# A change to a kernel

A Trainium2 kernel in Tile for eight cores. Each change is traced through the code before it is run; then its result is given, and at the end why.

## The inputs

From the reference program:

~~~python
D_MODEL = 1024
BATCH = 1
SEQ = 1024
DEPTH = 1
HEAD_DIM = 64
NA_HEADS = 8
NA_WIDTH = NA_HEADS * HEAD_DIM
NA_KR_MAX = 8
NA_KC = 16
GRID_W = 64
WG_HEADS = 8
WG_KV_HEADS = 2
WG_WIDTH = WG_HEADS * HEAD_DIM
WG_KV_WIDTH = WG_KV_HEADS * HEAD_DIM
WINDOW = 128
WG_BLOCK = 128
N_EXPERTS = 16
EC_CAPACITY_FACTOR = 2
D_FF = 2048
IN_SPLITS = (NA_WIDTH, NA_WIDTH, NA_WIDTH, WG_WIDTH, WG_KV_WIDTH, WG_KV_WIDTH, D_MODEL, D_MODEL)
IN_WIDTH = sum(IN_SPLITS)
LN_EPS = 1e-5
DN_ALPHA = (2 * DEPTH) ** 0.25
DN_BETA = (8 * DEPTH) ** -0.25
NEG_INF = -1e30
kernel_name = "hybrid_natten_wgqa_ecmoe_deepnorm"
_drawn_inputs = setup_float32
def setup_float32(seed: int = 0) -> dict:
    key = jax.random.key(0)
    ks = jax.random.split(key, 17)
    f = jnp.float32
    nrm = lambda k, shape, s: jax.random.normal(k, shape, f) * s
    L = DEPTH
    return {
        "x": nrm(ks[0], (BATCH, SEQ, D_MODEL), 1.0),
        "w_in": nrm(ks[1], (L, D_MODEL, IN_WIDTH), D_MODEL ** -0.5),
        "b_in": nrm(ks[2], (L, IN_WIDTH), 0.01),
        "rpb": nrm(ks[3], (L, NA_HEADS, 2 * NA_KR_MAX - 1, 2 * NA_KC - 1), 0.02),
        "sink": nrm(ks[4], (L, WG_HEADS), 0.5),
        "w_branch_a": nrm(ks[5], (L, NA_WIDTH, D_MODEL), DN_BETA * NA_WIDTH ** -0.5),
        "w_branch_b": nrm(ks[6], (L, WG_WIDTH, D_MODEL), DN_BETA * WG_WIDTH ** -0.5),
        "w_out": nrm(ks[7], (L, D_MODEL, D_MODEL), DN_BETA * D_MODEL ** -0.5),
        "ln1_g": 1.0 + nrm(ks[8], (L, D_MODEL), 0.02),
        "ln1_b": nrm(ks[9], (L, D_MODEL), 0.01),
        "w_router": nrm(ks[10], (L, D_MODEL, N_EXPERTS), D_MODEL ** -0.5),
        "w_gate": nrm(ks[11], (L, N_EXPERTS, D_MODEL, D_FF), D_MODEL ** -0.5),
        "w_up": nrm(ks[12], (L, N_EXPERTS, D_MODEL, D_FF), D_MODEL ** -0.5),
        "w_down": nrm(ks[13], (L, N_EXPERTS, D_FF, D_MODEL), DN_BETA * D_FF ** -0.5),
        "ln2_g": 1.0 + nrm(ks[14], (L, D_MODEL), 0.02),
        "ln2_b": nrm(ks[15], (L, D_MODEL), 0.01),
    }
def setup_float32(seed=0):
    import zlib
    import numpy as np
    out = dict(_drawn_inputs(seed))
    spreads = {}
    factors = {'b_in': 8.0,
     'rpb': 43.795,
     'sink': 8.0,
     'ln1_g': 2.751,
     'ln1_b': 5.488,
     'ln2_g': 8.262,
     'ln2_b': 16.474}
    for name, (base, spread) in spreads.items():
        noise = np.random.default_rng([zlib.crc32(name.encode()), seed]).standard_normal(out[name].shape)
        drawn = base * np.exp(spread * noise) if base else spread * noise
        out[name] = __import__('jax').numpy.asarray(drawn.astype(out[name].dtype))
    for name, factor in factors.items():
        out[name] = (out[name] * factor).astype(out[name].dtype)
    return out
def setup_inputs():
    return {k: jnp.asarray(v).astype(jnp.bfloat16) for k, v in setup_float32(0).items()}
~~~

## The kernel

This version passes the check below. Lines that stand in the diff are not repeated here, as marked.

~~~python
import numpy as np
import ml_dtypes
from concourse import mybir
import concourse.bass as bass
from concourse.kernels.custom_comms import mesh
BF = mybir.dt.bfloat16
F32 = mybir.dt.float32
I32 = mybir.dt.int32
Op = mybir.AluOpType
Act = mybir.ActivationFunctionType
X = mybir.AxisListType.X
G8 = [list(range(8))]
NEG = -1e30
ALPHA = 2.0 ** 0.25
KS = [0, 8, 24, 32]
def input_shard_spec():
    A = ("core_a", "core_b", "hbm")
    return {
        "w_gate": (None, A, None, None),
        "w_up": (None, A, None, None),
        "w_down": (None, A, None, None),
# ... lines 22 to 42 stand in the diff
    d = np.abs(s - q).astype(np.float32)
    out = np.zeros((8, 128, 384), np.float32)
    for h in range(8):
        out[h] = np.where(d <= 128, -(2.0 ** -(h + 1)) * d, NEG)
    return out
# ... lines 48 to 56 stand in the diff
    c_idx = nc.inline_tensor((1023 - tok).astype(np.int32).reshape(128, 16), name="c_idx")
# ... lines 58 to 64 stand in the diff
    def close(cm):
        cm.__exit__(None, None, None)
    psum_cm = tc.psum_pool(name="ps", bufs=1)
    ps = psum_cm.__enter__()
    def mm_tile(shape=(128, 512), dt=F32, name="mm"):
        return ps.tile(list(shape), dt, name=name, tag="mm", bufs=4)
    def tr_tile(shape=(128, 1024), dt=BF, name="tr"):
        return ps.tile(list(shape), dt, name=name, tag="tr", bufs=2)
    def acc_tile(shape=(128, 512), dt=F32, name="acc"):
        return ps.tile(list(shape), dt, name=name, tag="acc", bufs=2)
    flip = [0]
    def evac(o, i):
        flip[0] ^= 1
        if flip[0]:
# ... lines 79 to 148 stand in the diff
    for e in range(2):
        for j in range(4):
            for n in ("w_gate", "w_up"):
                pieces.append((e, n, j, ins[n][0, e].rearrange("(k p) f -> p k f", p=128)[:, :, 512 * j:512 * (j + 1)]))
        for j in range(4):
            pieces.append((e, "w_down", j, ins["w_down"][0, e].rearrange("(c p) f -> p c f", p=128)[:, 4 * j:4 * (j + 1), :]))
    W = {}
    def load_piece(i, pool, tag):
        e, n, j, src = pieces[i]
        shp = [128, 8, 512] if n != "w_down" else [128, 4, 1024]
        wt = pool.tile(shp, BF, name=f"w{i}", tag=tag)
        h = shp[1] // 2
# ... lines 161 to 276 stand in the diff
        load_piece(i, R2, f"s{i}")
    mixT = B.tile([128, 8, 128], BF, name="mixT")
    for c4 in range(2):
        pa, pb = mm_tile(), mm_tile()
        for c in range(4):
            cc = c4 * 4 + c
            for h in range(8):
                nc.tensor.matmul(pa[:, c * 128:(c + 1) * 128], wab[0:64, h, cc * 128:(cc + 1) * 128], rec[0:64, h, :],
# ... lines 285 to 324 stand in the diff
    nm = B.tile([128, 1], F32, name="nm")
    nc.vector.tensor_reduce(nm[:], pl[:, 0:16], X, Op.max, negate=True)
    aff = B.tile([128, 16], F32, name="aff")
    rsum = B.tile([128, 1], F32, name="rsum")
    nc.scalar.activation(aff[:], pl[:, 0:16], Act.Exp, bias=nm[:], scale=1.0, accum_out=rsum[:])
    rinv = B.tile([128, 1], F32, name="rinv")
    nc.vector.reciprocal(rinv[:], rsum[:])
    nc.vector.tensor_scalar(aff[:], aff[:], rinv[:], None, Op.mult)
    af = P.tile([128, 8, 2], F32, name="af")
    mesh.tile_mesh_alltoall_device(tc, af[:], aff[:].rearrange("p (s f) -> p s f", s=8), replica_groups=G8)
    close(cmB)
    cmL, L = open_pool(name="late", side="right", bufs=1, reuse_waits="tile")
    xall = L.tile([128, 8, 1024], BF, name="xall")
    mesh.tile_mesh_allgather_device(tc, xall[:], x1b[:], "R p f -> S p R f", replica_groups=G8)
    aff16 = af[:].rearrange("p a b -> p (a b)")
    key = P.tile([128, 16], F32, name="key")
    nc.vector.tensor_scalar(key[:], aff16, 1e-30, None, Op.add)
    ki = key[:].bitcast(I32)
    nc.vector.tensor_scalar(ki, ki, -1024, None, Op.bitwise_and)
    nc.vector.tensor_tensor(ki, ki, idx[:], Op.bitwise_or)
    def split3(src, nm):
        a3 = P.tile([128, 3, 16], BF, name=f"a3{nm}")
        r1 = P.tile([128, 16], F32, name=f"r1{nm}")
        r2 = P.tile([128, 16], F32, name=f"r2{nm}")
        nc.vector.tensor_copy(a3[:, 0, :], src)
        nc.vector.tensor_tensor(r1[:], src, a3[:, 0, :], Op.subtract)
        nc.vector.tensor_copy(a3[:, 1, :], r1[:])
        nc.vector.tensor_tensor(r2[:], r1[:], a3[:, 1, :], Op.subtract)
        nc.vector.tensor_copy(a3[:, 2, :], r2[:])
        return a3
    k3 = split3(key[:], "k")
    pt = tr_tile()
# ... lines 357 to 362 stand in the diff
            pm = mm_tile()
            for q in range(4):
                i = (hf * 4 + q) * 2 + e
# ... lines 366 to 388 stand in the diff
                kk = k4 * 4 + k
                for j in range(8):
                    nc.tensor.matmul(pm[:, k * 128:(k + 1) * 128], xall[:, j, kk * 128:(kk + 1) * 128], oh[:, j, e, :],
# ... lines 392 to 399 stand in the diff
            nc.tensor.matmul(pg[:, 0:3], oh[:, j, e, :], g3[:, :, 2 * j + e], start=(j == 0), stop=(j == 7))
        nc.vector.tensor_reduce(gate[:, e:e + 1], pg[:, 0:3], X, Op.add)
        pt = tr_tile()
# ... lines 403 to 409 stand in the diff
    ohA = M.tile([128, 8, 2, 128], BF, name="ohA")
    mesh.tile_mesh_alltoall_device(tc, ohA[:].rearrange("p r e f -> p r (e f)"), ohT[:].rearrange("p r e f -> p r (e f)"),
                                   replica_groups=G8)
# ... lines 413 to 420 stand in the diff
            pg, pu = mm_tile(), mm_tile()
            wg_, wu_ = W[(e, "w_gate", j)], W[(e, "w_up", j)]
            for c in range(4):
                for k in range(8):
                    nc.tensor.matmul(pg[:, c * 128:(c + 1) * 128], wg_[:, k, c * 128:(c + 1) * 128], xinT[:, k, e, :],
                                     start=(k == 0), stop=(k == 7))
            for c in range(4):
                for k in range(8):
                    nc.tensor.matmul(pu[:, c * 128:(c + 1) * 128], wu_[:, k, c * 128:(c + 1) * 128], xinT[:, k, e, :],
                                     start=(k == 0), stop=(k == 7))
            tg = M.tile([128, 512], BF, name="tg", tag="tg", bufs=2)
# ... lines 432 to 459 stand in the diff
~~~

## The check

Each version is built for the chip and then run in the instruction-level simulator with its race detector on. The run must end, and the outputs must be finite and agree with the reference within bounds. A version can fail by a data race, a semaphore race, a deadlock, NaN or inf, wrong values, a read of memory that it has not written, or a refusal by the build. The simulator fills memory that was never written with NaN and refuses most reads of bytes that still belong to an earlier tile. Tile gives a tile its slot at its first write; tiles of one tag take their slots in the order in which the code first writes them, while other ready work may be reordered; a deadlock over slots is found when the kernel is built.

## Change 1, to the kernel above

~~~diff
--- before.py
+++ after.py
@@ -22,21 +22,23 @@
     }
 def _bf(a):
     return np.ascontiguousarray(a).astype(ml_dtypes.bfloat16)
-def _na_mask():
-    m = np.full((128, 8, 12, 32), NEG, np.float32)
-    for h in range(2):
-        for w in range(4):
-            for rr in range(8):
-                for cc in range(16):
-                    r = 8 * h + 7 - rr
-                    c = 16 * w + 15 - cc
-                    r0 = min(max(r - 4, 0), 8)
-                    c0 = min(max(c - 8, 0), 48)
-                    kr = 4 * h + np.arange(12)
-                    kc = KS[w] + np.arange(32)
-                    ok = ((kr >= r0) & (kr < r0 + 8))[:, None] & ((kc >= c0) & (kc < c0 + 16))[None]
-                    m[rr * 16 + cc, h * 4 + w][ok] = 0.0
-    return m.reshape(128, 8 * 384)
+def _na_masks():
+    row = np.full((128, 2, 12), NEG, np.float32)
+    col = np.full((128, 4, 32), NEG, np.float32)
+    for rr in range(8):
+        for cc in range(16):
+            q = rr * 16 + cc
+            for h in range(2):
+                r = 8 * h + 7 - rr
+                r0 = min(max(r - 4, 0), 8)
+                kr = 4 * h + np.arange(12)
+                row[q, h][(kr >= r0) & (kr < r0 + 8)] = 0.0
+            for w in range(4):
+                c = 16 * w + 15 - cc
+                c0 = min(max(c - 8, 0), 48)
+                kc = KS[w] + np.arange(32)
+                col[q, w][(kc >= c0) & (kc < c0 + 16)] = 0.0
+    return np.concatenate([row.reshape(128, 24), col.reshape(128, 128)], 1)
 def _wg_bias():
     q = np.arange(128)[:, None]
     s = np.arange(384)[None] - 128
@@ -48,9 +50,8 @@
 def kernel(tc, ins, outs):
     nc = tc.nc
     out = outs[0]
-    eye = np.eye(128)
-    c_ident = nc.inline_tensor(_bf(np.concatenate([eye, eye[::-1]], 1)), name="c_ident")
-    c_mask = nc.inline_tensor(_bf(_na_mask()), name="c_mask")
+    c_ident = nc.inline_tensor(_bf(np.eye(128)), name="c_ident")
+    c_mask = nc.inline_tensor(_bf(_na_masks()), name="c_mask")
     c_wgb = nc.inline_tensor(_bf(_wg_bias()), name="c_wgb")
     c_iota = nc.inline_tensor(_bf(np.tile(np.arange(128.0)[None], (128, 1))), name="c_iota")
     tok = np.arange(128)[:, None, None] + 128 * np.arange(8)[None, :, None] + np.zeros((1, 1, 2))
@@ -58,7 +59,6 @@
     sel = (np.arange(48)[:, None] % 16 == np.arange(16)[None]).astype(np.float32)
     c_sel = nc.inline_tensor(_bf(sel), name="c_sel")
     rtab_d = nc.dram_tensor("rtab", (24, 64), BF, kind="Internal")
-    pools = []
     def open_pool(**kw):
         cm = tc.sbuf_pool(**kw)
         return cm, cm.__enter__()
@@ -79,70 +79,76 @@
             nc.vector.tensor_copy(o, i)
         else:
             nc.scalar.copy(o, i)
+    fl = lambda a: a.rearrange("p a b -> p (a b)")
     cmP, P = open_pool(name="persist", bufs=1)
     cmR1, R1 = open_pool(name="ring1", bufs=1)
     cmB, B = open_pool(name="poolB", side="right", bufs=1)
     cmA, A = open_pool(name="poolA", bufs=1)
     pid = nc.sync.partition_id()
+    gpid = nc.gpsimd.partition_id()
     xv = ins["x"][0].rearrange("(t p) d -> t p d", p=128)
+    wv = ins["w_in"][0].rearrange("(k p) c -> p k c", p=128)
+    bv = ins["b_in"][0].rearrange("(c o) -> c o", o=1)
+    ident_t = P.tile([128, 128], BF, name="ident")
+    ident = ident_t[:]
+    grow = A.tile([1, 4, 1024], BF, name="grow")
+    rt = A.tile([24, 64], BF, name="rt")
+    nc.gpsimd.memset(rt[:], 0.0)
+    nc.gpsimd.dma_start(out=rt[4:19, 16:47], in_=ins["rpb"][0, bass.ds(gpid, 1)].rearrange("o i j -> (o i) j"))
+    nc.scalar.dma_start(out=ident, in_=c_ident[:, :])
+    for i, n in enumerate(["ln1_g", "ln1_b", "ln2_g", "ln2_b"]):
+        nc.scalar.dma_start(out=grow[:, i, :], in_=ins[n][0:1, :])
     xs = []
+    for t in range(8):
+        xt = A.tile([128, 1024], BF, name=f"x{t}", tag="x", bufs=7)
+        (nc.scalar if t % 2 else nc.sync).dma_start(out=xt[:], in_=xv[t])
+        xs.append(xt)
     wqk = A.tile([128, 8, 384], BF, name="wqk")
-    wv = ins["w_in"][0].rearrange("(k p) c -> p k c", p=128)
-    ident2 = P.tile([128, 256], BF, name="ident2")
-    nc.scalar.dma_start(out=ident2[:], in_=c_ident[:, :])
-    ident, jrev = ident2[:, 0:128], ident2[:, 128:256]
-    for t in range(8):
-        xt = A.tile([128, 1024], BF, name=f"x{t}")
-        (nc.sync if t % 2 else nc.scalar).dma_start(out=xt[:], in_=xv[t])
-        xs.append(xt)
+    wg = A.tile([128, 8, 256], BF, name="wg")
+    bcol = A.tile([128, 3], BF, name="bcol")
+    bgc = A.tile([128, 2], BF, name="bgc")
     kvh = pid // 4
     offs = [pid * 64, pid * 64 + 1536, pid * 64 + 512, kvh * 64 + 2048, pid * 64 + 1024, kvh * 64 + 2176]
     for i, o in enumerate(offs):
         nc.sync.dma_start(out=wqk[:, :, i * 64:(i + 1) * 64], in_=wv[:, :, bass.ds(o, 64)])
-    bcol = A.tile([128, 3], BF, name="bcol")
-    bv = ins["b_in"][0].rearrange("(c o) -> c o", o=1)
-    for i, o in enumerate(offs):
-        nc.sync.dma_start(out=bcol[64 * (i % 2):64 * (i % 2) + 64, i // 2:i // 2 + 1], in_=bv[bass.ds(o, 64), :])
-    rt = A.tile([24, 64], BF, name="rt")
-    nc.vector.memset(rt[:], 0.0)
-    nc.sync.dma_start(out=rt[4:19, 16:47], in_=ins["rpb"][0, bass.ds(pid, 1)].rearrange("o i j -> (o i) j"))
-    nc.sync.dma_start(out=rtab_d[:, :], in_=rt[:])
+    nc.gpsimd.dma_start(out=rtab_d[:, :], in_=rt[:])
     gsk = A.tile([128, 1024], BF, name="gsk")
     for r in range(8):
         src = bass.AP(rtab_d, r * 64, [[1, 16], [1, 1008]])
-        nc.sync.dma_start(out=gsk[r * 16:(r + 1) * 16, 0:1008], in_=src)
-    nmask = A.tile([128, 8, 12, 32], BF, name="nmask")
-    nc.scalar.dma_start(out=nmask[:].rearrange("p a b c -> p (a b c)"), in_=c_mask[:, :])
-    wgb = A.tile([128, 385 + 257], BF, name="wgb")
-    nc.sync.dma_start(out=wgb[:, 0:384], in_=c_wgb[bass.ds(pid, 1)].rearrange("o p k -> (o p) k"))
+        nc.gpsimd.dma_start(out=gsk[r * 16:(r + 1) * 16, 0:1008], in_=src)
+    for i, o in enumerate(offs):
+        nc.sync.dma_start(out=bcol[64 * (i % 2):64 * (i % 2) + 64, i // 2:i // 2 + 1], in_=bv[bass.ds(o, 64), :])
+    for i in range(2):
+        nc.sync.dma_start(out=bgc[:, i:i + 1], in_=bv[bass.ds(pid * 128 + 2304 + 1024 * i, 128), :])
+    nmask = A.tile([128, 152], BF, name="nmask")
+    nc.scalar.dma_start(out=nmask[:], in_=c_mask[:, :])
+    wgb = A.tile([128, 384], BF, name="wgb")
+    nc.sync.dma_start(out=wgb[:], in_=c_wgb[bass.ds(pid, 1)].rearrange("o p k -> (o p) k"))
     skc = A.tile([128, 1], BF, name="skc")
     nc.sync.dma_start(out=skc[:], in_=ins["sink"][0:1, bass.ds(pid, 1)].broadcast_to([128, 1]))
+    for i in range(2):
+        nc.sync.dma_start(out=wg[:, :, i * 128:(i + 1) * 128], in_=wv[:, :, bass.ds(pid * 128 + 2304 + 1024 * i, 128)])
     xo = B.tile([128, 1024], BF, name="xo")
     nc.sync.dma_start(out=xo[:], in_=ins["x"][0, bass.ds(pid * 128, 128), :])
-    wgt = B.tile([128, 8, 2048], BF, name="wgt")
+    wab = B.tile([128, 8, 1024], BF, name="wab")
+    for k in range(0, 8, 4):
+        nc.sync.dma_start(out=wab[0:64, k:k + 4], in_=ins["w_branch_a"][0].rearrange("(h p) d -> p h d", p=64)[:, k:k + 4])
+        nc.sync.dma_start(out=wab[64:128, k:k + 4], in_=ins["w_branch_b"][0].rearrange("(h p) d -> p h d", p=64)[:, k:k + 4])
+    wo = B.tile([128, 8, 1024], BF, name="wo")
     for k in range(0, 8, 2):
-        nc.sync.dma_start(out=wgt[:, k:k + 2, :], in_=wv[:, k:k + 2, 2304:4352])
-    wab = B.tile([128, 8, 1024], BF, name="wab")
-    nc.sync.dma_start(out=wab[0:64], in_=ins["w_branch_a"][0].rearrange("(h p) d -> p h d", p=64))
-    nc.sync.dma_start(out=wab[64:128], in_=ins["w_branch_b"][0].rearrange("(h p) d -> p h d", p=64))
-    wo = B.tile([128, 8, 1024], BF, name="wo")
-    for k in range(0, 8, 4):
-        nc.sync.dma_start(out=wo[:, k:k + 4, :], in_=ins["w_out"][0].rearrange("(k p) d -> p k d", p=128)[:, k:k + 4, :])
-    brow = B.tile([1, 2048], BF, name="brow")
-    nc.scalar.dma_start(out=brow[:], in_=ins["b_in"][0:1, 2304:4352])
+        nc.sync.dma_start(out=wo[:, k:k + 2, :], in_=ins["w_out"][0].rearrange("(k p) d -> p k d", p=128)[:, k:k + 2, :])
     wr = B.tile([128, 8, 16], BF, name="wr")
-    nc.scalar.dma_start(out=wr[:], in_=ins["w_router"][0].rearrange("(k p) e -> p k e", p=128))
-    gb = P.tile([128, 4, 1024], BF, name="gb")
-    for i, n in enumerate(["ln1_g", "ln1_b", "ln2_g", "ln2_b"]):
-        nc.scalar.dma_start(out=gb[:, i, :], in_=ins[n][0:1, :].broadcast_to([128, 1024]))
+    nc.sync.dma_start(out=wr[:], in_=ins["w_router"][0].rearrange("(k p) e -> p k e", p=128))
     iota = P.tile([128, 128], BF, name="iota")
-    nc.scalar.dma_start(out=iota[:], in_=c_iota[:, :])
+    nc.sync.dma_start(out=iota[:], in_=c_iota[:, :])
     idx = P.tile([128, 16], I32, name="idx")
-    nc.scalar.dma_start(out=idx[:], in_=c_idx[:, :])
+    nc.sync.dma_start(out=idx[:], in_=c_idx[:, :])
     sel48 = P.tile([48, 16], BF, name="sel48")
-    nc.scalar.dma_start(out=sel48[:], in_=c_sel[:, :])
+    nc.sync.dma_start(out=sel48[:], in_=c_sel[:, :])
     ones = P.tile([128, 128], BF, name="ones")
     nc.vector.memset(ones[:], 1.0)
+    mhalfc = P.tile([128, 1], BF, name="mhalfc")
+    nc.vector.memset(mhalfc[:], -0.5)
     mhalf = P.tile([128, 1], F32, name="mhalf")
     nc.vector.memset(mhalf[:], -0.5)
     pieces = []
@@ -161,116 +167,145 @@
         nc.sync.dma_start(out=wt[:, 0:h, :], in_=src[:, 0:h, :])
         nc.sync.dma_start(out=wt[:, h:, :], in_=src[:, h:, :])
         W[(e, n, j)] = wt
-    N1, N2 = 2, 9
+    N1, N2 = 4, 11
     for i in range(N1):
         load_piece(i, R1, f"s{i}")
+    gb = P.tile([128, 4, 1024], BF, name="gb")
+    for i in range(4):
+        for hf in range(2):
+            pm = mm_tile()
+            nc.tensor.matmul(pm[:], ones[0:1, :], grow[0:1, i, hf * 512:(hf + 1) * 512], start=True, stop=True)
+            evac(gb[:, i, hf * 512:(hf + 1) * 512], pm[:])
     bna = A.tile([128, 8, 12, 32], BF, name="bna")
+    g2 = A.tile([128, 2, 12, 48], BF, name="g2")
     gv = gsk[:].rearrange("p (i j) -> p i j", j=64)
-    for t in range(8):
-        h, w = t // 4, t % 4
+    for h in range(2):
         i0 = 4 * (1 - h)
-        j0 = 16 + KS[w] - 16 * w
-        nrow = 12
-        nc.gpsimd.tensor_tensor(bna[:, t], gv[:, i0:i0 + nrow, j0:j0 + 32], nmask[:, t], Op.add)
-    nc.gpsimd.tensor_copy(wgb[:, 384:385], skc[:])
-    nc.gpsimd.tensor_copy(wgb[:, 385:641], wgb[:, 0:256])
-    nc.gpsimd.tensor_copy(wgb[:, 641:642], skc[:])
+        nc.gpsimd.tensor_tensor(g2[:, h, :, 0:48], gv[:, i0:i0 + 12, 0:48],
+                                nmask[:, 12 * h:12 * h + 12].unsqueeze(2).broadcast_to([128, 12, 48]), Op.add)
+        for w in range(4):
+            j0 = 16 + KS[w] - 16 * w
+            eng = nc.gpsimd if w % 2 else nc.vector
+            eng.tensor_tensor(bna[:, 4 * h + w], g2[:, h, :, j0:j0 + 32],
+                              nmask[:, 24 + 32 * w:56 + 32 * w].unsqueeze(1).broadcast_to([128, 12, 32]), Op.add)
+    nsk = A.tile([128, 1], F32, name="nsk")
+    nc.vector.tensor_scalar(nsk[:], skc[:], -1.0, None, Op.mult)
+    SW = [A.tile([128, 385], F32, name=f"sw{i}") for i in range(3)]
+    for i in range(3):
+        nc.vector.tensor_copy(SW[i][:, 0:1], nsk[:])
     xT = A.tile([128, 8, 1024], BF, name="xT")
-    for t in range(8):
-        pt = tr_tile()
-        for k in range(8):
-            nc.tensor.transpose(pt[:, k * 128:(k + 1) * 128], xs[t][:, k * 128:(k + 1) * 128], ident)
-        evac(xT[:, :, t * 128:(t + 1) * 128], pt[:].rearrange("p (k c) -> p k c", k=8))
-    qkv = A.tile([128, 3, 1024], BF, name="qkv")
+    kT_ = A.tile([128, 1024], BF, name="kT_")
+    qwg = A.tile([128, 1024], BF, name="qwg")
+    vwT = A.tile([128, 1024], BF, name="vwT")
+    vnT = A.tile([64, 4, 16, 32], BF, name="vnT")
     qna = A.tile([64, 8, 8, 16], BF, name="qna")
+    vwg = A.tile([128, 8, 64], BF, name="vwg")
+    vna = A.tile([128, 4, 4, 64], BF, name="vna")
     for hf in range(2):
+        for t in range(4 * hf, 4 * hf + 4):
+            pt = tr_tile()
+            for k in range(8):
+                nc.tensor.transpose(pt[:, k * 128:(k + 1) * 128], xs[t][:, k * 128:(k + 1) * 128], ident)
+            evac(xT[:, :, t * 128:(t + 1) * 128], pt[:].rearrange("p (k c) -> p k c", k=8))
+        s = slice(hf * 512, (hf + 1) * 512)
         for g in range(3):
             pm = mm_tile()
             for k in range(8):
-                nc.tensor.matmul(pm[:], wqk[:, k, g * 128:(g + 1) * 128], xT[:, k, hf * 512:(hf + 1) * 512],
-                                 start=(k == 0), stop=(k == 7))
+                nc.tensor.matmul(pm[:], wqk[:, k, g * 128:(g + 1) * 128], xT[:, k, s], start=(k == 0), stop=(k == 7))
             if g == 0:
-                nc.vector.tensor_scalar(qna[:, hf * 4:hf * 4 + 4].rearrange("p w r c -> p r w c"),
-                                        pm[0:64].rearrange("p (r w c) -> p r w c", r=8, w=4),
-                                        bcol[0:64, 0:1], 0.125, Op.add, Op.mult)
-                nc.vector.tensor_scalar(qkv[64:128, 0, hf * 512:(hf + 1) * 512], pm[64:128], bcol[64:128, 0:1], 0.125,
-                                        Op.add, Op.mult)
+                for w in range(4):
+                    nc.vector.tensor_scalar(qna[:, hf * 4 + w, ::-1, ::-1],
+                                            pm[0:64].rearrange("p (r w c) -> p r w c", r=8, w=4)[:, :, w, :],
+                                            bcol[0:64, 0:1], 0.125, Op.add, Op.mult)
+                nc.vector.tensor_scalar(qwg[64:128, s], pm[64:128], bcol[64:128, 0:1], 0.125, Op.add, Op.mult)
+            elif g == 1:
+                nc.scalar.activation(kT_[:, s], pm[:], Act.Identity, bias=bcol[:, 1:2], scale=1.0)
             else:
-                nc.vector.tensor_scalar(qkv[:, g, hf * 512:(hf + 1) * 512], pm[:], bcol[:, g:g + 1], None, Op.add)
-    QT, KT, VT = qkv[:, 0, :], qkv[:, 1, :], qkv[:, 2, :]
-    vwg = A.tile([128, 8, 64], BF, name="vwg")
-    pt = tr_tile()
-    for n in range(8):
-        nc.tensor.transpose(pt[:, n * 64:(n + 1) * 64], VT[64:128, n * 128:(n + 1) * 128], ident[64:128, 64:128])
-    nc.vector.tensor_copy(vwg[:].rearrange("p a b -> p (a b)"), pt[:, 0:512])
-    vna = A.tile([128, 16, 64], BF, name="vna")
-    VTg = VT.rearrange("p (r c) -> p r c", c=64)
-    KTg = KT.rearrange("p (r c) -> p r c", c=64)
-    pt = tr_tile()
-    for g in range(4):
+                nc.vector.tensor_scalar(vwT[64:128, s], pm[64:128], bcol[64:128, 2:3], None, Op.add)
+                pv = pm[0:64].rearrange("p (r c) -> p r c", c=64)
+                for w in range(4):
+                    o_ = vnT[:, w, 8 * hf:8 * hf + 8, :]
+                    i_ = pv[:, :, KS[w]:KS[w] + 32]
+                    if w % 2:
+                        nc.scalar.activation(o_, i_, Act.Identity, bias=bcol[0:64, 2:3], scale=1.0)
+                    else:
+                        nc.vector.tensor_scalar(o_, i_, bcol[0:64, 2:3], None, Op.add)
+        pt = tr_tile()
+        for n in range(4):
+            nc.tensor.transpose(pt[:, n * 64:(n + 1) * 64], vwT[64:128, s][:, n * 128:(n + 1) * 128], ident[64:128, 64:128])
+        pt2 = tr_tile()
         for w in range(4):
-            c = g * 4 + w
-            vst = A.tile([64, 128], BF, name="vst", tag="vst", bufs=4)
-            nc.gpsimd.tensor_copy(vst[:].rearrange("p (a b) -> p a b", a=4), VTg[0:64, 4 * g:4 * g + 4, KS[w]:KS[w] + 32])
-            nc.tensor.transpose(pt[:, c * 64:(c + 1) * 64], vst[:], ident[0:64, 0:64])
-    nc.vector.tensor_copy(vna[:].rearrange("p a b -> p (a b)"), pt[:])
+            for g in range(2):
+                c = 2 * w + g
+                nc.tensor.transpose(pt2[:, c * 64:(c + 1) * 64],
+                                    vnT[:, w, 8 * hf + 4 * g:8 * hf + 4 * g + 4, :].rearrange("p a b -> p (a b)"),
+                                    ident[0:64, 0:64])
+        nc.vector.tensor_copy(fl(vwg[:, 4 * hf:4 * hf + 4]), pt[:, 0:256])
+        nc.scalar.copy(vna[:, :, 2 * hf:2 * hf + 2, :], pt2[:, 0:512].rearrange("p (w g d) -> p w g d", w=4, g=2))
+    KTg = kT_[:].rearrange("p (r c) -> p r c", c=64)
     yT = A.tile([128, 1024], BF, name="yT")
     yTg = yT[:].rearrange("p (r c) -> p r c", c=64)
-    def softmax_pv(S, ncol, nkey, vlist, po, dst):
+    def softmax_pT(S, bias, Sx, nkey, sink):
         negm = A.tile([128, 1], F32, name="negm", tag="negm", bufs=4)
-        nc.vector.tensor_reduce(negm[:], S, X, Op.max, negate=True)
+        o = 1 if sink else 0
+        nc.vector.tensor_tensor_reduce(Sx[:, o:o + nkey], S, bias, -1.0, nsk[:] if sink else 3.0e38, Op.add, Op.min, negm[:])
         pr = A.tile([128, 385], BF, name="pr", tag="pr", bufs=4)
         rs = A.tile([128, 1], F32, name="rs", tag="rs", bufs=4)
-        nc.scalar.activation(pr[:, 0:ncol], S, Act.Exp, bias=negm[:], scale=1.0, accum_out=rs[:])
+        nc.scalar.activation(pr[:, 0:o + nkey], Sx[:, 0:o + nkey], Act.Exp, bias=negm[:], scale=-1.0, accum_out=rs[:])
+        dg = A.tile([128, 128], BF, name="dg", tag="dg", bufs=4)
         ri = A.tile([128, 1], F32, name="ri", tag="ri", bufs=4)
         nc.vector.reciprocal(ri[:], rs[:])
-        nc.vector.tensor_scalar(pr[:, 0:nkey], pr[:, 0:nkey], ri[:], None, Op.mult)
-        ptt = tr_tile()
+        nc.gpsimd.tensor_scalar(dg[:], ident, ri[:], None, Op.mult)
+        ptt = mm_tile()
         for j in range(nkey // 128):
-            nc.tensor.transpose(ptt[:, j * 128:(j + 1) * 128], pr[:, j * 128:(j + 1) * 128], ident)
+            nc.tensor.matmul(ptt[:, j * 128:(j + 1) * 128], pr[:, o + j * 128:o + (j + 1) * 128], dg[:], start=True, stop=True)
         pT = A.tile([128, 384], BF, name="pT", tag="pT", bufs=4)
-        nc.scalar.copy(pT[:, 0:nkey], ptt[:, 0:nkey])
-        acc = acc_tile()
-        for j in range(nkey // 128):
-            nc.tensor.matmul(acc[po:po + 64, 0:128], vlist[j], pT[:, j * 128:(j + 1) * 128],
-                             start=(j == 0), stop=(j == nkey // 128 - 1))
-        nc.vector.tensor_copy(dst, acc[po:po + 64, 0:128] if po else acc[0:64, 0:128].rearrange("p (r c) -> p r c", c=16))
-    for t in range(8):
-        n = t
-        lo, hi = max(n - 1, 0), min(n + 1, 7)
-        nkey = (hi - lo + 1) * 128
-        S = mm_tile()
-        bs = wgb[:, 0:385] if n not in (0, 7) else (wgb[:, 128:385] if n == 0 else wgb[:, 385:642])
-        nc.tensor.matmul(S[:, 0:nkey + 1], ident, bs, start=True, stop=False)
-        nc.tensor.matmul(S[:, 0:nkey], QT[64:128, n * 128:(n + 1) * 128], KT[64:128, lo * 128:lo * 128 + nkey],
-                         start=False, stop=True)
-        softmax_pv(S[:, 0:nkey + 1], nkey + 1, nkey, [vwg[:, b, :] for b in range(lo, hi + 1)], 64,
-                   yT[64:128, n * 128:(n + 1) * 128])
-        h, w = t // 4, t % 4
-        S = mm_tile()
-        nc.tensor.matmul(S[:, 0:384], jrev, bna[:, t].rearrange("p a b -> p (a b)"), start=True, stop=False)
-        nc.tensor.matmul(S[:, 0:384].rearrange("p (a b) -> p a b", b=32), qna[:, t].rearrange("p r c -> p (r c)"),
-                         KTg[0:64, 4 * h:4 * h + 12, KS[w]:KS[w] + 32], start=False, stop=True)
-        softmax_pv(S[:, 0:384], 384, 384, [vna[:, (h + j) * 4 + w, :] for j in range(3)], 0,
-                   yTg[0:64, 8 * h:8 * h + 8, 16 * w:16 * w + 16])
+        evac(pT[:, 0:nkey], ptt[:, 0:nkey])
+        return pT
+    th = A.tile([128, 8, 2, 128], BF, name="th")
+    thR = B.tile([128, 8, 2, 128], BF, name="thR")
+    def gate_block(g, hf):
+        pm = tr_tile((128, 512), F32)
+        for k in range(8):
+            nc.tensor.matmul(pm[:], wg[:, k, g * 128:(g + 1) * 128], xT[:, k, hf * 512:(hf + 1) * 512],
+                             start=(k == 0), stop=(k == 7))
+        nc.scalar.activation(th[:, 4 * hf:4 * hf + 4, g, :], pm[:].rearrange("p (a b) -> p a b", a=4), Act.Tanh,
+                             bias=bgh[:, g:g + 1], scale=0.5)
+    bgh = A.tile([128, 2], F32, name="bgh")
+    nc.vector.tensor_scalar(bgh[:], bgc[:], 0.5, None, Op.mult)
+    for h in range(2):
+        accN, accW = acc_tile(), acc_tile()
+        for w in range(4):
+            n = 4 * h + w
+            lo, hi = max(n - 1, 0), min(n + 1, 7)
+            nkey = (hi - lo + 1) * 128
+            b0 = 128 if n == 0 else 0
+            SN, S = mm_tile(), mm_tile()
+            nc.tensor.matmul(SN[:, 0:384].rearrange("p (a b) -> p a b", b=32), qna[:, n].rearrange("p r c -> p (r c)"),
+                             KTg[0:64, 4 * h:4 * h + 12, KS[w]:KS[w] + 32], start=True, stop=True)
+            nc.tensor.matmul(S[:, 0:nkey], qwg[64:128, n * 128:(n + 1) * 128], kT_[64:128, lo * 128:lo * 128 + nkey],
+                             start=True, stop=True)
+            SNx = A.tile([128, 384], F32, name="snx", tag="snx", bufs=3)
+            pN = softmax_pT(SN[:, 0:384], bna[:, n].rearrange("p a b -> p (a b)"), SNx, 384, False)
+            pW = softmax_pT(S[:, 0:nkey], wgb[:, b0:b0 + nkey], SW[n % 3], nkey, True)
+            for j in range(3):
+                nc.tensor.matmul(accN[0:64, w * 128:(w + 1) * 128], vna[:, w, h + j, :], pN[:, j * 128:(j + 1) * 128],
+                                 start=(j == 0), stop=(j == 2))
+            for j in range(nkey // 128):
+                nc.tensor.matmul(accW[64:128, w * 128:(w + 1) * 128], vwg[:, lo + j, :], pW[:, j * 128:(j + 1) * 128],
+                                 start=(j == 0), stop=(j == nkey // 128 - 1))
+            if w % 2 == 1 and h == 0:
+                gate_block(0, w // 2)
+                gate_block(1, w // 2)
+        for w in range(4):
+            nc.vector.tensor_copy(yTg[0:64, 8 * h:8 * h + 8, 16 * w:16 * w + 16],
+                                  accN[0:64, w * 128:(w + 1) * 128].rearrange("p (r c) -> p r c", c=16)[:, ::-1, ::-1])
+        nc.scalar.copy(yT[64:128, h * 512:(h + 1) * 512], accW[64:128, :])
+        if h == 0:
+            mesh.tile_mesh_alltoall_device(tc, thR[:].rearrange("p r g f -> p r (g f)"),
+                                           th[:].rearrange("p r g f -> p r (g f)"), replica_groups=G8)
     rec = B.tile([128, 8, 128], BF, name="rec")
     mesh.tile_mesh_alltoall_device(tc, rec[:], yT[:].rearrange("p (s f) -> p s f", s=8), replica_groups=G8)
-    xoT = B.tile([128, 8, 128], BF, name="xoT")
-    pt = tr_tile()
-    for k in range(8):
-        nc.tensor.transpose(pt[:, k * 128:(k + 1) * 128], xo[:, k * 128:(k + 1) * 128], ident)
-    nc.vector.tensor_copy(xoT[:].rearrange("p a b -> p (a b)"), pt[:])
-    th = B.tile([128, 16, 128], BF, name="th")
-    for c4 in range(4):
-        pm = mm_tile()
-        for c in range(4):
-            cc = c4 * 4 + c
-            for k in range(8):
-                nc.tensor.matmul(pm[:, c * 128:(c + 1) * 128], wgt[:, k, cc * 128:(cc + 1) * 128], xoT[:, k, :],
-                                 start=(k == 0), stop=False)
-            nc.tensor.matmul(pm[:, c * 128:(c + 1) * 128], brow[0:1, cc * 128:(cc + 1) * 128], ones[0:1, :],
-                             start=False, stop=True)
-        nc.scalar.activation(th[:, c4 * 4:c4 * 4 + 4, :].rearrange("p a b -> p (a b)"), pm[:], Act.Tanh, scale=0.5)
     close(cmA)
     cmR2, R2 = open_pool(name="ring2", bufs=1, reuse_waits="tile")
     for i in range(N1, N1 + N2):
@@ -285,40 +320,43 @@
                                  start=(h == 0), stop=(h == 7))
                 nc.tensor.matmul(pb[:, c * 128:(c + 1) * 128], wab[64:128, h, cc * 128:(cc + 1) * 128], rec[64:128, h, :],
                                  start=(h == 0), stop=(h == 7))
-        ta = B.tile([128, 512], BF, name="ta", tag="ta", bufs=2)
-        tb = B.tile([128, 512], BF, name="tb", tag="tb", bufs=2)
-        fl = lambda a: a.rearrange("p a b -> p (a b)")
-        nc.vector.scalar_tensor_tensor(ta[:], fl(th[:, c4 * 4:c4 * 4 + 4, :]), 1.0, pa[:], Op.add, Op.mult)
-        nc.vector.scalar_tensor_tensor(tb[:], fl(th[:, 8 + c4 * 4:8 + c4 * 4 + 4, :]), 1.0, pb[:], Op.add, Op.mult)
-        nc.vector.tensor_tensor(fl(mixT[:, c4 * 4:c4 * 4 + 4, :]), ta[:], tb[:], Op.add)
+        ta = B.tile([128, 4, 128], BF, name="ta", tag="ta", bufs=2)
+        tb = B.tile([128, 4, 128], BF, name="tb", tag="tb", bufs=2)
+        v4 = lambda a: a[:].rearrange("p (a b) -> p a b", a=4)
+        nc.vector.scalar_tensor_tensor(ta[:], thR[:, c4 * 4:c4 * 4 + 4, 0, :], 1.0, v4(pa), Op.add, Op.mult)
+        nc.vector.scalar_tensor_tensor(tb[:], thR[:, c4 * 4:c4 * 4 + 4, 1, :], 1.0, v4(pb), Op.add, Op.mult)
+        nc.vector.tensor_tensor(mixT[:, c4 * 4:c4 * 4 + 4, :], ta[:], tb[:], Op.add)
     res = B.tile([128, 1024], F32, name="res")
-    st = B.tile([128, 2, 6], F32, name="st")
-    for hf in range(2):
+    st = B.tile([128, 4, 6], F32, name="st")
+    for hf in range(4):
+        s = slice(hf * 256, (hf + 1) * 256)
         py = acc_tile()
         for k in range(8):
-            nc.tensor.matmul(py[:], mixT[:, k, :], wo[:, k, hf * 512:(hf + 1) * 512], start=(k == 0), stop=(k == 7))
-        nc.vector.scalar_tensor_tensor(res[:, hf * 512:(hf + 1) * 512], xo[:, hf * 512:(hf + 1) * 512], 2.0 * ALPHA, py[:],
-                                       Op.mult, Op.add)
-        nc.vector.bn_stats(st[:, hf, :], res[:, hf * 512:(hf + 1) * 512])
-    def ln(pool, src, stats, eps, gi, dst, nm):
+            nc.tensor.matmul(py[:, 0:256], mixT[:, k, :], wo[:, k, s], start=(k == 0), stop=(k == 7))
+        nc.vector.scalar_tensor_tensor(res[:, s], xo[:, s], 2.0 * ALPHA, py[:, 0:256], Op.mult, Op.add)
+        nc.vector.bn_stats(st[:, hf, :], res[:, s])
+    def ln(pool, src, stats, eps, gi, dst, nm, done=None):
         mv = pool.tile([128, 2], F32, name=f"mv{nm}")
         nc.vector.bn_aggr(mv[:], stats)
         ve = pool.tile([128, 1], F32, name=f"ve{nm}")
         nc.vector.tensor_scalar(ve[:], mv[:, 1:2], eps, None, Op.add)
         rstd = pool.tile([128, 1], F32, name=f"rstd{nm}")
         nc.gpsimd.tensor_tensor(rstd[:], ve[:], mhalf[:], Op.pow)
-        for hf in range(2):
-            s = slice(hf * 512, (hf + 1) * 512)
-            nc.vector.tensor_scalar(src[:, s], src[:, s], mv[:, 0:1], rstd[:], Op.subtract, Op.mult)
-            nc.vector.tensor_tensor(src[:, s], src[:, s], gb[:, gi, s], Op.mult)
-            nc.vector.tensor_tensor(dst[:, s], src[:, s], gb[:, gi + 1, s], Op.add)
+        sl = [slice(0, 512), slice(512, 1024)]
+        for s in sl:
+            nc.vector.scalar_tensor_tensor(src[:, s], src[:, s], mv[:, 0:1], gb[:, gi, s], Op.subtract, Op.mult)
+        for i, s in enumerate(sl):
+            nc.vector.scalar_tensor_tensor(dst(i), src[:, s], rstd[:], gb[:, gi + 1, s], Op.mult, Op.add)
+            if done:
+                done(i)
     x1b = P.tile([128, 1024], BF, name="x1b")
-    ln(B, res, st[:].rearrange("p a b -> p (a b)"), 4e-5, 0, x1b, "1")
+    ln(B, res, fl(st[:]), 4e-5, 0, lambda i: x1b[:, 512 * i:512 * i + 512], "1")
     x1T = B.tile([128, 8, 128], BF, name="x1T")
     pt = tr_tile()
     for k in range(8):
         nc.tensor.transpose(pt[:, k * 128:(k + 1) * 128], x1b[:, k * 128:(k + 1) * 128], ident)
-    nc.vector.tensor_copy(x1T[:].rearrange("p a b -> p (a b)"), pt[:])
+    nc.vector.tensor_copy(fl(x1T[:, 0:4]), pt[:, 0:512])
+    nc.scalar.copy(fl(x1T[:, 4:8]), pt[:, 512:1024])
     pl = acc_tile()
     for k in range(8):
         nc.tensor.matmul(pl[:, 0:16], x1T[:, k, :], wr[:, k, :], start=(k == 0), stop=(k == 7))
@@ -357,6 +395,8 @@
     nc.tensor.transpose(pt[0:48, 0:128], k3[:].rearrange("p a b -> p (a b)"), ident)
     kT = P.tile([48, 128], BF, name="kT")
     nc.vector.tensor_copy(kT[:], pt[0:48, 0:128])
+    nkey = P.tile([128, 16], F32, name="nkey")
+    nc.vector.tensor_scalar(nkey[:], key[:], -1.0, None, Op.mult)
     krow = L.tile([128, 2, 1024], F32, name="krow")
     for e in range(2):
         for hf in range(2):
@@ -366,23 +406,35 @@
                 nc.tensor.matmul(pm[:, q * 128:(q + 1) * 128], sel48[:, i:i + 1].broadcast_to([48, 128]), kT[:],
                                  start=True, stop=True)
             evac(krow[:, e, hf * 512:(hf + 1) * 512], pm[:])
+    ACT_T, POOL_T = (2, 4, 6), (0,)
+    radj = P.tile([128, 8], F32, name="radj")
+    for t in range(8):
+        nc.gpsimd.memset(radj[:, t:t + 1], 64.0 * len(ACT_T) - (0.5 if t in ACT_T else 0.0))
     oh = P.tile([128, 8, 2, 128], BF, name="oh")
+    xinT = P.tile([128, 8, 2, 128], BF, name="xinT")
+    gate = P.tile([128, 2], F32, name="gate")
+    ghalf = P.tile([128, 2], F32, name="ghalf")
+    ohT = P.tile([128, 8, 2, 128], BF, name="ohT")
+    g3 = None
     for e in range(2):
         cs = []
         for t in range(8):
             ct = L.tile([128, 1024], BF, name=f"c{e}_{t}")
-            nc.vector.tensor_scalar(ct[:], krow[:, e, :], key[:, 2 * t + e:2 * t + e + 1], None, Op.is_lt)
+            sc = slice(2 * t + e, 2 * t + e + 1)
+            if t in ACT_T:
+                nc.scalar.activation(ct[:], krow[:, e, :], Act.Sign, bias=nkey[:, sc], scale=1.0)
+            else:
+                (nc.gpsimd if t in POOL_T else nc.vector).tensor_scalar(ct[:], krow[:, e, :], key[:, sc], None, Op.is_lt)
             cs.append(ct)
         pr = acc_tile()
         for j in range(8):
             for t in range(8):
-                nc.tensor.matmul(pr[:, j:j + 1], cs[t][:, j * 128:(j + 1) * 128], ones[:, 0:1], start=(t == 0), stop=(t == 7))
+                nc.tensor.matmul(pr[:, j:j + 1], cs[t][:, j * 128:(j + 1) * 128],
+                                 mhalfc[:] if t in ACT_T else ones[:, 0:1], start=(t == 0), stop=(t == 7))
         rank = P.tile([128, 8], F32, name=f"rank{e}")
-        nc.vector.tensor_copy(rank[:], pr[:, 0:8])
+        nc.vector.tensor_tensor(rank[:], pr[:, 0:8], radj[:], Op.add)
         for j in range(8):
             nc.vector.tensor_scalar(oh[:, j, e, :], iota[:], rank[:, j:j + 1], None, Op.is_equal)
-    xinT = P.tile([128, 8, 2, 128], BF, name="xinT")
-    for e in range(2):
         for k4 in range(2):
             pm = mm_tile()
             for k in range(4):
@@ -392,8 +444,6 @@
                                      start=(j == 0), stop=(j == 7))
             evac(xinT[:, k4 * 4:k4 * 4 + 4, e, :], pm[:].rearrange("p (a b) -> p a b", a=4))
     g3 = split3(aff16, "g")
-    gate = P.tile([128, 2], F32, name="gate")
-    ohT = P.tile([128, 8, 2, 128], BF, name="ohT")
     for e in range(2):
         pg = acc_tile()
         for j in range(8):
@@ -403,7 +453,6 @@
         for j in range(8):
             nc.tensor.transpose(pt[:, j * 128:(j + 1) * 128], oh[:, j, e, :], ident)
         nc.vector.tensor_copy(ohT[:, :, e, :], pt[:].rearrange("p (a b) -> p a b", a=8))
-    ghalf = P.tile([128, 2], F32, name="ghalf")
     nc.vector.tensor_scalar(ghalf[:], gate[:], 0.5, None, Op.mult)
     close(cmL)
     cmM, M = open_pool(name="moe", side="right", bufs=1, reuse_waits="tile")
@@ -413,8 +462,9 @@
     for i in range(N1 + N2, 24):
         s = i % (N1 + N2)
         load_piece(i, R1 if s < N1 else R2, f"s{s}")
-    oe = M.tile([128, 2, 1024], BF, name="oe")
-    oall = [M.tile([128, 8, 1024], BF, name=f"oall{e}") for e in range(2)]
+    oe = M.tile([128, 2, 2, 512], BF, name="oe")
+    oall = {}
+    pc = [None, None]
     for e in range(2):
         hT = M.tile([128, 16, 128], BF, name="hT", tag="hT", bufs=2)
         for j in range(4):
@@ -432,28 +482,34 @@
             nc.scalar.activation(tg[:], pg[:], Act.Tanh, scale=0.5)
             sg = M.tile([128, 512], BF, name="sg", tag="sg", bufs=2)
             nc.vector.scalar_tensor_tensor(sg[:], tg[:], 1.0, pg[:], Op.add, Op.mult)
-            nc.vector.tensor_tensor(hT[:, 4 * j:4 * j + 4, :].rearrange("p a b -> p (a b)"), sg[:], pu[:], Op.mult)
+            nc.vector.tensor_tensor(fl(hT[:, 4 * j:4 * j + 4, :]), sg[:], pu[:], Op.mult)
+        if e == 1:
+            for hf in range(2):
+                pc[hf] = tr_tile((128, 512), F32)
+                for r in range(8):
+                    nc.tensor.matmul(pc[hf][:], ohA[:, r, 0, :], oall[(0, hf)][:, r, :], start=(r == 0), stop=False)
         for hf in range(2):
             po = acc_tile()
             for c in range(16):
                 nc.tensor.matmul(po[:], hT[:, c, :], W[(e, "w_down", c // 4)][:, c % 4, hf * 512:(hf + 1) * 512],
                                  start=(c == 0), stop=(c == 15))
-            nc.scalar.activation(oe[:, e, hf * 512:(hf + 1) * 512], po[:], Act.Copy, scale=ghalf[:, e:e + 1])
-        mesh.tile_mesh_allgather_device(tc, oall[e][:], oe[:, e, :], "R p f -> S p R f", replica_groups=G8)
+            nc.scalar.activation(oe[:, e, hf, :], po[:], Act.Copy, scale=ghalf[:, e:e + 1])
+            oall[(e, hf)] = M.tile([128, 8, 512], BF, name=f"oall{e}{hf}", tag=f"oall{e}{hf}")
+            mesh.tile_mesh_allgather_device(tc, oall[(e, hf)][:], oe[:, e, hf, :], "R p f -> S p R f", replica_groups=G8)
     r2 = M.tile([128, 1024], F32, name="r2")
     st2 = M.tile([128, 2, 6], F32, name="st2")
     for hf in range(2):
         s = slice(hf * 512, (hf + 1) * 512)
-        pc = acc_tile()
-        for e in range(2):
-            for r in range(8):
-                nc.tensor.matmul(pc[:], ohA[:, r, e, :], oall[e][:, r, s], start=(e == 0 and r == 0), stop=(e == 1 and r == 7))
-        nc.vector.scalar_tensor_tensor(r2[:, s], x1b[:, s], ALPHA, pc[:], Op.mult, Op.add)
+        for r in range(8):
+            nc.tensor.matmul(pc[hf][:], ohA[:, r, 1, :], oall[(1, hf)][:, r, :], start=False, stop=(r == 7))
+        nc.vector.scalar_tensor_tensor(r2[:, s], x1b[:, s], ALPHA, pc[hf][:], Op.mult, Op.add)
         nc.vector.bn_stats(st2[:, hf, :], r2[:, s])
-    ob = M.tile([128, 1024], BF, name="ob")
-    ln(M, r2, st2[:].rearrange("p a b -> p (a b)"), 1e-5, 2, ob, "2")
-    fin = M.tile([128, 8, 1024], BF, name="fin")
-    mesh.tile_mesh_allgather_device(tc, fin[:], ob[:], "R p f -> S p R f", replica_groups=G8)
-    nc.scalar.dma_start(out=out[0].rearrange("(r p) d -> p r d", p=128), in_=fin[:])
+    ob = [M.tile([128, 512], BF, name=f"ob{i}") for i in range(2)]
+    ov = out[0].rearrange("(r p) d -> p r d", p=128)
+    def send(i):
+        fin = M.tile([128, 8, 512], BF, name=f"fin{i}", tag=f"oall0{i}")
+        mesh.tile_mesh_allgather_device(tc, fin[:], ob[i][:], "R p f -> S p R f", replica_groups=G8)
+        nc.scalar.dma_start(out=ov[:, :, 512 * i:512 * i + 512], in_=fin[:])
+    ln(M, r2, fl(st2[:]), 1e-5, 2, lambda i: ob[i][:], "2", send)
     for c in (cmM, cmR2, cmR1, cmP, psum_cm):
         close(c)
~~~

### Trace

1. The diff, hunk by hunk.
 - `_na_mask` [128, 3072] becomes `_na_masks` [128, 152], 24 row columns plus 128 column ones. `c_ident` loses its reversed half and `pools` goes.
 - Loads: `gpid`, `grow`, `x` with bufs=7, `wg`, `bgc`, the rtab chain on gpsimd, `wgb` cut to 384, `wgt`/`brow` gone, `mhalfc` added.
 - Rings go to 4 + 11 slots. `gb` is now built by K=1 matmuls (tag mm). `g2`, `bna`, `SW` are new.
 - QKV is reorganised per half, with `vnT`, reversed `qna` and a new `vna` layout. Softmax gets a negated score and a `dg` matmul. Gates are computed by channel and exchanged by a new alltoall into `thR`.
 - Mixing uses 3-D operands, `py` comes in four pieces, `ln` is fused.
 - Ranking gains ACT Sign and POOL compares with `radj`.
 - MoE: `oall` is split in four, `pc` sits in tr banks, and output goes in two halves, `fin` on tags `oall00`/`oall01`.

2. Masks and `gsk`. DMA writes `gsk` columns 0:1008. The read `gv[:, i0:i0 + 12, 0:48]` ends, for i0=4, at 15*64+47 = 1007, the last written column. j0 is 16, 8, 8, 0, so `j0:j0 + 32` ends at 48, inside `g2`. For w=3 the column mask is 120:152, inside `nmask`. A key masked twice gives -2e30, finite in bf16.

3. Query reversal. The mask row rr*16+cc belongs to r=8h+7-rr, c=16w+15-cc. `qna[:, hf*4 + w, ::-1, ::-1]` puts query (7-rr, 15-cc) at (rr, cc), so scores meet `bna` without `jrev`. The output read `[:, ::-1, ::-1]` undoes it. Both are negative free-dimension steps; partitions keep their unit step.

4. V layout. `vnT` takes rows 8hf..8hf+7, columns KS[w]..+32. `pt2` holds block c=2w+g and goes to `vna[:, :, 2 * hf:2 * hf + 2, :]`. The reader `vna[:, w, h + j, :]` wants row groups h..h+2, i.e. rows 4h..4h+11, which matches `KTg[0:64, 4 * h:4 * h + 12, ...]`. `vwg` gets n=0..3 at 4hf+n. The unwritten lower halves of `qwg` and `vwT` are never read.

5. Softmax. `tensor_tensor_reduce(Sx, S, bias, -1.0, ..., Op.add, Op.min, negm)` is laid out as Sx = -(S+bias), with negm the minimum from `nsk` or 3e38, that is minus the maximum. Exp with scale=-1.0 then gives exp(x - max).
 With a sink, column 0 of `SW` is -sink, written once for each of the three tiles, and `o=1` shifts the keys. n=0: keys 0..255, bias from 128. n=3: 384 keys, `SW[0]` columns 1:385. n=7: 256 keys, `SW[1]`.
 `pr` from column 1 starts on 2 bytes, and the Trainium skill's SBUF page lets a bf16 operand start at any multiple of its element size. pr^T times diag(ri) is the normalised transpose. One tensor input is in PSUM and one in SBUF, as the PSUM page requires.

6. PSUM. mm 4 + tr 2 + acc 2 = 8 banks, and a [128, 512] F32 tr tile is 2 KiB, one bank. Does `start=True` for w=1 spoil w=0 in `accN`? The PSUM page says `first_mm` clears bits, not data, and w=0's group has already stopped. Do `SN` (rows 0-63) and `S` (rows 64-127) share a bank from different row tiles? They are separate tiles, hence separate banks; so are `pt`/`pt2` and `accN`/`accW`.
 `pc[0]` and `pc[1]` stay open across the e=1 down matmuls. Those write acc banks, and no later `tr_tile` is asked for.

7. Slots. `x7` needs `x0`'s slot, freed by eight transposes on TensorE. If the scalar queue stood at the `x7` load, would the scalar evacuations of `gb` stall, then the mm ring, then those transposes? A slot is given at first write, and other ready work may go ahead; no earlier `x` tile depends on `x7`. The evacuations and `x0`'s transposes can be ordered before that DMA. Per w the mm order is SN, S, ptt, ptt, and each is evacuated by work needing no later mm tile. No cycle follows.

8. Space, in bytes, 32-byte rounding; limit about 208 KiB.
 P 24512; R1 4*8192 = 32768; B: 2048+16384+16384+256+4096+2048+2048+2048+2048+4096+2048 plus 352 small = 53856.
 A: `grow` 8192, x 14336, `wqk` 6144, `wg` 4096, `gsk` 2048, `bna` 6144, `g2` 2304, SW 4704, `xT` 16384, `kT_`/`qwg`/`vwT`/`qna`/`vna`/`yT` 12288, `vnT` 4096, `vwg` 1024, pr 3200, pT 3072, dg 1024, `th` 4096, snx 4608, rest about 1760: 99520. Sum 210656, fitting by about 2,200.
 Later: R2 90112 with B gives 201248; with L (57344) 204736; with M (about 59552) 206944. All fit.

9. Gates. Core pid loads columns 2304+1024i+128pid, and 2304 is where the gate splits start. The four `gate_block` calls cover both g and both hf; `bgh` is assigned before the first call. `thR[p, src, g, tok]` holds channel 128*src+p, which is chunk cc of `pa`/`pb`. `th` is complete before the alltoall. pid-indexed DMAs stay on sync; the rpb one is on gpsimd with `gpid`.

10. Ranking. Sign(krow-key) times -0.5, summed over 128 keys, is gt - 64 + eq/2. Three ACT blocks leave -192, plus 0.5 only where block j itself is in ACT_T. `radj[:, t]` adds 192, less 0.5 for t in (2, 4, 6): exactly gt. Keys are unique by their low ten bits, and half-integers are exact in F32. Column 2t+e matches `af`. So `rank` is unchanged in value, and `oh` for e is finished before `xinT` reads it.

11. Norms and end. (src-mean)*g, then *rstd + b, equals the old form. Four `bn_stats` of 256 fill all of `st`. 24 pieces over 15 slots: piece 15 takes slot 0 from piece 0, piece 23 slot 8 from piece 8, all read in e=0 work.
 `fin0` takes `oall00`'s slot, whose last readers are the `pc[0]` matmuls, which precede `r2`, `ob` and so this core's send. A peer's write must also wait for this core; the exchange's ready handling sits in `mesh`, whose code is not printed, but the destination tile is passed to it as before.

12. Operand legality. gpsimd `dg`, `g2` and compare touch SBUF only. `bias=bcol[:, 1:2]` is a bf16 pointer bias on ScalarE; the ScalarE pages allow per-partition pointers, and the Trainium skill does not say that bf16 is refused. That, and the `tensor_tensor_reduce` form, stay small build risks.

13. Weighing. No certain fault was found. The riskiest new access is the remote write of `fin` into `oall0{i}`, closed locally by the shared tag and the `pc` reads; next is the margin of about 2,200 bytes of step 8. The forecast is a pass.

Verdict before the run: it passes the check (chance of passing: 77 in 100).

### Result

The version passed the check.

## Why change 1 passed

A near version read memory that it had not written, or went out of bounds:

~~~text
concourse.bass_interp.WorkerFailure: Worker process crashed during simulation: 1 (exit code 1), 2 (exit code 1), 3 (exit code 1), 4 (exit code 1), 5 (exit code 1), 6 (exit code 1), 7 (exit code 1), 8 (exit code 1)
Worker 1 raised RuntimeError: Attempt to read data for sbuf tensor gsk_150 (id: 21) accessed memory that's partially uninitialized
(The other workers' errors are in this exception's `raised`, and on stderr.)
~~~

From that version to this one:

~~~diff
--- before.py
+++ after.py
@@ -178,10 +178,10 @@
             evac(gb[:, i, hf * 512:(hf + 1) * 512], pm[:])
     bna = A.tile([128, 8, 12, 32], BF, name="bna")
-    g2 = A.tile([128, 2, 12, 64], BF, name="g2")
+    g2 = A.tile([128, 2, 12, 48], BF, name="g2")
     gv = gsk[:].rearrange("p (i j) -> p i j", j=64)
     for h in range(2):
         i0 = 4 * (1 - h)
-        nc.gpsimd.tensor_tensor(g2[:, h, :, 0:63], gv[:, i0:i0 + 12, 0:63],
-                                nmask[:, 12 * h:12 * h + 12].unsqueeze(2).broadcast_to([128, 12, 63]), Op.add)
+        nc.gpsimd.tensor_tensor(g2[:, h, :, 0:48], gv[:, i0:i0 + 12, 0:48],
+                                nmask[:, 12 * h:12 * h + 12].unsqueeze(2).broadcast_to([128, 12, 48]), Op.add)
         for w in range(4):
             j0 = 16 + KS[w] - 16 * w
@@ -234,12 +234,13 @@
         for n in range(4):
             nc.tensor.transpose(pt[:, n * 64:(n + 1) * 64], vwT[64:128, s][:, n * 128:(n + 1) * 128], ident[64:128, 64:128])
+        pt2 = tr_tile()
         for w in range(4):
             for g in range(2):
-                c = 4 + 2 * w + g
-                nc.tensor.transpose(pt[:, c * 64:(c + 1) * 64],
+                c = 2 * w + g
+                nc.tensor.transpose(pt2[:, c * 64:(c + 1) * 64],
                                     vnT[:, w, 8 * hf + 4 * g:8 * hf + 4 * g + 4, :].rearrange("p a b -> p (a b)"),
                                     ident[0:64, 0:64])
         nc.vector.tensor_copy(fl(vwg[:, 4 * hf:4 * hf + 4]), pt[:, 0:256])
-        nc.scalar.copy(vna[:, :, 2 * hf:2 * hf + 2, :], pt[:, 256:768].rearrange("p (w g d) -> p w g d", w=4, g=2))
+        nc.scalar.copy(vna[:, :, 2 * hf:2 * hf + 2, :], pt2[:, 0:512].rearrange("p (w g d) -> p w g d", w=4, g=2))
     KTg = kT_[:].rearrange("p (r c) -> p r c", c=64)
     yT = A.tile([128, 1024], BF, name="yT")
~~~

The place where this could most easily have broken is the read of `gsk`. The DMA fills only `gsk[r * 16:(r + 1) * 16, 0:1008]` of a tile 1024 columns wide, so columns 1008 to 1023 are never written.

The near version read `gv[:, i0:i0 + 12, 0:63]` over rows of 64. At h=0, i0 is 4, the last row is 15, and the read ran to column 15*64+62 = 1022, which is 15 columns past the last one written. The message names `gsk_150` as partially uninitialized. The read is this one, since no other line of the kernel reads `gsk` and these lines differ between the versions. At h=1 the last column was 11*64+62 = 766, which was harmless.

The passing line reads `gv[:, i0:i0 + 12, 0:48]`, which ends at 15*64+47 = 1007, exactly the last written column. Nothing is lost: the starts `j0` are 16, 8, 8 and 0, so `j0:j0 + 32` ends at 48 at most, the full width of the new `g2`.

The deciding rule comes from the check as stated, and the message shows it at work: a `tensor_tensor` such as this one may not read never-written memory. Reading 48 columns instead of 63 changes which bytes are read, not the values that are used. The run says nothing of timing or of the chip.

The trace in hindsight. Step 2 decided it: "the read `gv[:, i0:i0 + 12, 0:48]` ends, for i0=4, at 15*64+47 = 1007, the last written column" is the exact line that the near version lacked, and the recount agrees. Step 8's total recounts as 210656, with about 2,200 bytes left.

One detail of step 1 is false: it lists `bna` among the new tiles, but the line `bna = A.tile([128, 8, 12, 32], BF, name="bna")` is unchanged context in the diff, and only the way it is filled is new.

Step 13 ranked the `fin` write and the space margin as riskiest, although the near run shows the `gsk` edge was the fragile one. Step 11 rested on `mesh` code that is not printed, and step 7 on the builder's ordering. The pass settles the two build doubts of step 12, the bf16 pointer bias and the `tensor_tensor_reduce` form, and the slot question of step 7.

To carry over. When a strided view is widened or hoisted ahead of several narrower reads, compute the last flat column that it touches at the largest row offset and compare it with the last column that the DMA wrote, not with the tile's width.
